# A change to a kernel

A Trainium2 kernel in raw Bass. Each change is traced through the code before it is run; then its result is given, and at the end why.

## The inputs

From the reference program:

~~~python
D_MODEL = 1024
BATCH = 1
SEQ = 512
DEPTH = 2
DEC_BATCH = 1
DEC_SEQ = 64
PAST_LEN = 512
CHUNK = 64
CONV_WIDTH = 3
D_CONV = D_MODEL
N_HEADS = 8
QK_NOPE = 128
QK_ROPE = 64
QK_DIM = QK_NOPE + QK_ROPE
V_DIM = D_MODEL // N_HEADS
Q_LORA = 384
KV_LORA = 256
D_FF = 4 * D_MODEL
ROPE_THETA = 10000.0
EPS = 1e-6
Q_BLOCK = 128
SM_SCALE = QK_DIM ** -0.5
NEG_INF = -1e30
OFF_C = D_CONV
OFF_X = 2 * D_CONV
OFF_Q = 3 * D_CONV
OFF_KV = OFF_Q + Q_LORA
OFF_PE = OFF_KV + KV_LORA
OFF_GA = OFF_PE + QK_ROPE
OFF_GB = OFF_GA + D_MODEL
D_IN = OFF_GB + D_MODEL
kernel_name = "hybrid_shortconv_mla_stream_step"
_drawn_inputs = setup_inputs
def setup_inputs(seed: int = 0) -> dict:
    key = jax.random.key(seed)
    ks = jax.random.split(key, 24)
    f32 = jnp.float32
    def nrm(k, shape, scale):
        return jax.random.normal(k, shape, f32) * scale
    def gain(k, n):
        return 1.0 + 0.05 * jax.random.normal(k, (DEPTH, n), f32)
    return {
        "x_prompt": nrm(ks[0], (BATCH, SEQ, D_MODEL), 1.0),
        "x_sample": nrm(ks[1], (DEC_BATCH, DEC_SEQ, D_MODEL), 1.0),
        "cache_ckv": nrm(ks[2], (DEPTH, DEC_BATCH, PAST_LEN, KV_LORA), 1.0),
        "cache_kpe": nrm(ks[3], (DEPTH, DEC_BATCH, PAST_LEN, QK_ROPE), 1.0),
        "state_conv": nrm(ks[4], (DEPTH, DEC_BATCH, CONV_WIDTH - 1, D_CONV), 1.0),
        "w_in": nrm(ks[5], (DEPTH, D_MODEL, D_IN), D_MODEL ** -0.5),
        "conv_w": nrm(ks[6], (DEPTH, CONV_WIDTH, D_CONV), CONV_WIDTH ** -0.5),
        "w_uq": nrm(ks[7], (DEPTH, Q_LORA, N_HEADS * QK_DIM), Q_LORA ** -0.5),
        "w_uk": nrm(ks[8], (DEPTH, KV_LORA, N_HEADS * QK_NOPE), KV_LORA ** -0.5),
        "w_uv": nrm(ks[9], (DEPTH, KV_LORA, N_HEADS * V_DIM), KV_LORA ** -0.5),
        "w_o": nrm(ks[10], (DEPTH, D_MODEL, D_MODEL), D_MODEL ** -0.5),
        "w1": nrm(ks[11], (DEPTH, D_MODEL, D_FF), D_MODEL ** -0.5),
        "w2": nrm(ks[12], (DEPTH, D_FF, D_MODEL), D_FF ** -0.5),
        "g_pre_mix": gain(ks[13], D_MODEL),
        "g_post_mix": gain(ks[14], D_MODEL),
        "g_pre_ffn": gain(ks[15], D_MODEL),
        "g_post_ffn": gain(ks[16], D_MODEL),
        "g_q": gain(ks[17], Q_LORA),
        "g_kv": gain(ks[18], KV_LORA),
    }
def setup_inputs(seed=0):
    import zlib
    import numpy as np
    out = dict(_drawn_inputs(seed))
    spreads = {}
    factors = {'g_q': 8.0}
    for name, (base, spread) in spreads.items():
        noise = np.random.default_rng([zlib.crc32(name.encode()), seed]).standard_normal(out[name].shape)
        drawn = base * np.exp(spread * noise) if base else spread * noise
        out[name] = __import__('jax').numpy.asarray(drawn.astype(out[name].dtype))
    for name, factor in factors.items():
        out[name] = (out[name] * factor).astype(out[name].dtype)
    return out
~~~

## The kernel

This version passes the check below. Parts that the changes do not touch are left out, as marked.

~~~python
from contextlib import ExitStack
import numpy as np
import concourse.bass as bass
from concourse import mybir
F32 = mybir.dt.float32
F32R = mybir.dt.float32r
ALU = mybir.AluOpType
ACT = mybir.ActivationFunctionType
AXX = mybir.AxisListType.X
AXXY = mybir.AxisListType.XY
P = 128
D = 1024
DEPTH = 2
# ... lines 14 to 17 left out
HEADS = 8
# ... lines 19 to 21 left out
DFF = 4 * D
# ... lines 23 to 28 left out
GROUPS = DFF // 512
WARM = 27
N_P1, N_HEAD, N_WO, N_GRP = 6, 5, 8, 4
NB = N_P1 + N_HEAD * HEADS + N_WO + 2 * N_GRP * GROUPS
FIRST_PAIR = 2
# ... lines 34 to 36 left out
SLOT_HD = [1, 2, 3, 0, 4]
# ... lines 38 to 45 left out
def n_w1(g, j):
    return NBC + 4 * (g - FIRST_PAIR) + j if g >= FIRST_PAIR else n_wo(8) + 4 * g + j
# ... lines 48 to 55 left out
def slots_pair(g, p):
    return EARLY if g == 2 or (g, p) == (GROUPS - 1, 1) else LATE
# ... lines 58 to 61 left out
def ffn_loads():
# ... lines 63 to 66 left out
    for g in range(3, GROUPS - 1):
        order += [("pair", g, 1, 0), ("pair", g, 1, 1)]
        if g < GROUPS - 2:
# ... lines 70 to 73 left out
        if g < GROUPS - 2:
# ... lines 75 to 78 left out
    for block in order:
        if block[0] == "pair":
            s = slots_pair(block[1], block[2])[block[3]]
        else:
            s = (slot_w1 if block[0] == "w1" else slot_w2)(block[1], block[2])
        uses[s] += 1
        use_of[block] = uses[s]
# ... lines 86 to 90 left out
    return USE_OF["w2", g, j]
def pair_landed(L, g, p, i):
# ... lines 93 to 98 stand in the diff
WO_A = [R3 + m for m in range(8)]
WO_B = [R3 + m for m in range(8, 16)]
# ... lines 101 to 112 left out
def r_pair(g, p, i):
    return R5 + 7 * pair_no(0, g, p) + i
# ... lines 115 to 123 left out
STEPS = GROUPS - 2
# ... lines 125 to 156 left out
def square_slots():
    slots, users = {}, {}
# ... lines 159 to 163 left out
        slots[value] = len(used) % n, used[-n] if len(used) >= n else None
        used.append(value)
    return slots
SQ_SLOTS = square_slots()
# ... lines 168 to 185 left out
class Plan:
    def __init__(self, nc, ctx):
# ... lines 188 to 191 left out
        def semaphore(name):
            return ctx.enter_context(nc.semaphore(name))
# ... lines 194 to 223 left out
        self.ring_full = semaphore("ring_full")
        self.ring_free = semaphore("ring_free")
        self.w2_full = semaphore("w2_full")
        self.w2_free = semaphore("w2_free")
        self.ones_made = semaphore("ones_made")
        self.sum_hi = semaphore("sum_hi")
# ... lines 230 to 301 left out
        self.f_hi = semaphore("f_hi")
        self.f_lo = semaphore("f_lo")
# ... lines 304 to 310 stand in the diff
        self.pair_lo = semaphore("pair_lo")
        self.latents_stored = semaphore("latents_stored")
# ... lines 313 to 316 left out
        self.slots = [self.slot0, self.slot1, self.slot2, self.slot3, self.slot4, self.slot5, self.slot6, self.slot7]
        self.x_landed = [self.x_landed0, self.x_landed1, self.x_landed2, self.x_landed3,
                         self.x_landed4, self.x_landed5, self.x_landed6, self.x_landed7]
    def memory(self):
# ... lines 321 to 329 left out
        def split(name, shape, raw=False):
# ... lines 331 to 333 left out
            if not raw:
# ... lines 335 to 353 left out
        p1 = mark[0]
# ... lines 355 to 414 left out
        slots = mark[0]
# ... lines 416 to 422 left out
        self.ft, self.ff = put("ft", [P, 2, NH]), put("ff", [P, 2, NH])
# ... lines 424 to 426 left out
        def at(name, offset, shape, dt=F32):
# ... lines 428 to 437 left out
        self.u1, self.u2 = at("pair_u1", sums + tile + row, [P, NH]), at("pair_u2", sums + tile + 2 * row, [P, NH])
        assert p1 + 3 * tile + 3 * row <= shared and sums + tile + 3 * row <= slots
        assert small_at + 3 * tile <= clear
    def mixed(self, t, k):
        lo, raw = (self.ml[t], self.mraw[t]) if t < 3 or k < 3 else (self.ml_end, self.mraw_end)
# ... lines 443 to 448 left out
    def half_slot(self, s, i):
        cs = slice(512 * i, 512 * (i + 1))
        hi, lo, raw = self.slot(s)
        return hi[:, cs], lo[:, cs], raw[:, cs]
    def slot(self, s):
        if s < 5:
            return self.wh[:, s, :], self.wl[:, s, :], self.wraw[:, s, :]
        return self.w8h[:, s - 5, :], self.w8l[:, s - 5, :], self.w8raw[:, s - 5, :]
# ... lines 457 to 462 left out
def full(L, idx):
    return L * RING + (idx + 1)
# ... lines 465 to 468 left out
def w2_filled(L, g, k):
    return L * W2N + (16 * w2_step(g) + k + 1)
# ... lines 471 to 499 left out
def f_ready(L, g, half):
    return f_at(L, g, half, 2 if g >= FIRST_PAIR and half == 1 else 3)
# ... lines 502 to 515 left out
class Own:
    def __init__(self, dve, sem, base):
        self.dve, self.sem, self.base, self.n = dve, sem, base, 0
    def step(self, ins):
        ins.then_inc(self.sem, 1)
        self.n += 1
    def wait(self, back=0):
# ... lines 523 to 526 left out
def program(nc, x_in, consts, tables, blocks, small, uv, cache_t, cache_n, cache_pe,
            x_out, kv_out, kpe_out, conv_out):
    with ExitStack() as ctx:
# ... lines 530 to 536 stand in the diff
def loads(nc, block, pl, x_in, consts, tables, blocks, small, uv, cache_t, cache_n, cache_pe, x_out):
    @block.sync
    def _(sp):
        def slot_load(L, n, s):
            sp.dma_start(pl.slot(s)[2], blocks[L * NB + n]).then_inc(pl.slots[s], 16)
        def x_load(i, half):
            two = slice(2 * i, 2 * i + 2)
            sp.dma_start(pl.x[:, two, cols(half)], x_in[:, two, cols(half)]).then_inc(pl.x_landed[4 * half + i], 16)
        def even_small(L, p):
            both = small[L * 5 + p]
            values = pl.sraw[:, SV:SPE].rearrange("p (c h d) -> p c h d", c=CC, h=2)
            sp.dma_start(pl.sraw[:, 0:SKT], both[:, 0:UV]).then_inc(pl.small_landed, 16)
            sp.dma_start(pl.sraw[:, SKT:SV], both[:, UKT:UPE]).then_inc(pl.small_landed, 16)
            for h in range(2):
                of_h = both[:, SWE * h + UV:SWE * h + UKT].rearrange("p (c d) -> p c d", c=CC)
                sp.dma_start(values[:, :, h, :], of_h).then_inc(pl.small_landed, 16)
            sp.dma_start(pl.sraw[:, SPE:SME], both[:, UPE:SWE]).then_inc(pl.small_landed, 16)
        def odd_small(L, p):
            of_h = small[L * 5 + p][:, SWE:SWE + SWO]
            sp.dma_start(pl.sraw[:, 0:SKT], of_h[:, 0:UV]).then_inc(pl.small_landed, 16)
            sp.dma_start(pl.sraw[:, SKT:SMO], of_h[:, UKT:UPE]).then_inc(pl.small_landed, 16)
        first = pl.slot(SLOT_P1[0])[2]
        sp.dma_start(pl.consts[:, C_EPS:], consts[:, C_EPS:]).then_inc(pl.consts_landed, 16)
        x_load(0, 0)
        sp.dma_start(first[:, 0:512], blocks[0][:, 0:512]).then_inc(pl.first_landed, 16)
        x_load(1, 0)
        sp.dma_start(first[:, 512:1024], blocks[0][:, 512:1024]).then_inc(pl.slots[SLOT_P1[0]], 16)
# ... lines 564 to 567 left out
        sp.dma_start(pl.consts[:, 0:C_EPS], consts[:, 0:C_EPS]).then_inc(pl.ones_landed, 16)
# ... lines 569 to 573 left out
        for L in range(DEPTH):
            if L > 0:
                for b, j in ((0, 0), (1, 0), (2, 1), (3, 2), (4, 2), (5, 3)):
                    sp.wait_ge(pl.w2_full, w2_block_done(L - 1, GROUPS - 1, j))
                    slot_load(L, b, SLOT_P1[b])
                sp.wait_ge(pl.s_valued, L * 4)
# ... lines 580 to 582 left out
            sp.wait_ge(pl.row_sum, 2 * L + 1)
            sp.dma_start(pl.cos[:, :], tables[0]).then_inc(pl.tables_landed, 16)
            sp.dma_start(pl.sin[:, :], tables[1]).then_inc(pl.tables_landed, 16)
            for i, b in ((2, 0), (1, 2), (4, 4)):
                sp.wait_ge(pl.ring_full, full(L, r_p1(1, b)))
                slot_load(L, n_head(0, i), SLOT_HD[i])
            for p in range(HEADS // 2):
                for e in range(2):
                    for i in range(N_HEAD):
                        if i == 2:
                            sp.wait_ge(pl.absorbed, L * HEADS + p * 2 + (e + 1))
                            if e == 0:
                                odd_small(L, p)
                            elif p < HEADS // 2 - 1:
                                even_small(L, p + 1)
                            else:
                                sp.dma_start(pl.sraw[:, 0:SMV], small[L * 5 + HEADS // 2][:, 0:SMV]) \
                                    .then_inc(pl.small_landed, 16)
                        if p * 2 + e == HEADS - 1 and i == 2:
                            sp.dma_start(pl.ctraw[:, :, 0:PAST], cache_t[L]).then_inc(pl.cache_landed, 16)
                            for rows in (slice(0, ROPE), slice(ROPE, P)):
                                sp.dma_start(pl.kcraw[rows, 0:PAST], cache_pe[L]).then_inc(pl.cache_landed, 16)
                            sp.wait_ge(pl.scored, (L + 1) * HEADS * KT)
                            sp.dma_start(pl.naraw[:, :, :], cache_n[L]).then_inc(pl.nat_landed, 16)
                        sp.wait_ge(pl.ring_full, p * 20 + full(L, r_hd(e, i, 1)))
                        sp.dma_start(pl.slot(SLOT_HD[i])[2], blocks[L * NB + p * 10 + (n_head(e + 1, i))]) \
                            .then_inc(pl.slots[SLOT_HD[i]], 16)
            sp.wait_ge(pl.merged, L * HEADS + HEADS)
            for m in range(5, 8):
                slot_load(L, n_wo(m), SLOT_WO[m])
            sp.wait_ge(pl.s_valued, L * 4 + 2)
            sp.dma_start(pl.sraw[:, 0:SMV], uv[L]).then_inc(pl.small_landed, 16)
            def after_w1(g, j):
                sp.wait_ge(pl.ring_full, full(L, r_w1(g, 1, j)))
            def after_w2(g, j):
                sp.wait_ge(pl.w2_full, w2_block_done(L, g, j))
            def after_pair(g, p, i):
                sp.wait_ge(pl.ring_full, full(L, r_pair(g, p, i)))
            def w1_load(g, j):
                slot_load(L, n_w1(g, j), slot_w1(g, j))
# ... lines 623 to 629 stand in the diff
                    w1_load(g, j)
            for g in range(2):
                for j in range(4):
                    after_w1(g, j)
# ... lines 634 to 647 stand in the diff
            w2_load(2, 1)
            after_pair(2, 1, 6)
# ... lines 650 to 673 stand in the diff
            w2_load(7, 0)
            after_pair(7, 0, 6)
            w2_load(6, 1)
            w2_load(6, 2)
            after_pair(7, 1, 4)
            w2_load(7, 1)
            w2_load(6, 3)
            after_pair(7, 1, 6)
            w2_load(7, 2)
            w2_load(7, 3)
        sp.wait_ge(pl.x_new, x_new(DEPTH - 1, "post_a", KC - 1))
        sp.dma_start(x_out[:, :, cols(0)], pl.x[:, :, cols(0)]).then_inc(pl.x_stored, 16)
        for i, (m0, m1) in enumerate(TAIL_MOVED):
# ... lines 687 to 695 stand in the diff
        pool.sem_inc(pl.pv_read, 1)
        def key_rope(L, half):
            cs, n = cols(half), 2 * L + half
            pool.wait_ge(pl.key_swapped, n + 1)
            if half == 1:
                pool.wait_ge(pl.key_roped, n)
            nc.gpsimd.tensor_tensor(pl.rope1_t[:, :], pl.kpe[:, cs], pl.cos[:, cs], ALU.mult) \
                .then_inc(pl.key_turned, 1)
            nc.gpsimd.tensor_tensor(pl.rope1_s[:, half, :], pl.rope1_s[:, half, :], pl.sin[:, cs], ALU.mult) \
                .then_inc(pl.key_turned, 1)
            pool.wait_ge(pl.key_turned, 3 * n + 2)
            nc.gpsimd.tensor_tensor(pl.rope1_t[:, :], pl.rope1_t[:, :], pl.rope1_s[:, half, :], ALU.add) \
                .then_inc(pl.key_turned, 1)
            pool.wait_ge(pl.key_turned, 3 * n + 3)
            pool.wait_ge(pl.rooted, root(L, ("rx_a", "rx_b")[half]))
            nc.gpsimd.tensor_tensor(pl.kpe[:, cs], pl.rope1_t[:, :], pl.rx[:, cs], ALU.mult) \
                .then_inc(pl.key_roped, 1)
        for L in range(DEPTH):
# ... lines 714 to 719 stand in the diff
                .then_inc(pl.tail_moved, 1)
def scalar_engine(nc, block, pl, x_in, x_out, kv_out, kpe_out, conv_out):
    act = nc.scalar
    @block.scalar
    def _(eng):
        def weight_hi(L, n, s, use):
            eng.wait_ge(pl.slots[s], (L * SLOT_USES[s] + use) * 16)
            hi, _, raw = pl.slot(s)
            act.activation(hi, raw, ACT.Copy).then_inc(pl.weights_hi, 1)
# ... lines 729 to 736 left out
        def square_of(src, value, slot, first):
            if value in SQ_SLOTS:
                _, last_user = SQ_SLOTS[value]
                if last_user:
                    eng.wait_ge(pl.summed, last_user + 2)
                act.activation(slot, src, ACT.Square).then_inc(pl.squared, 1)
# ... lines 743 to 752 left out
        def ring_root(dst, L, idx):
            eng.wait_ge(pl.ring_full, full(L, idx))
# ... lines 755 to 770 left out
        def next_norm(L, name, m, half, col, new, part=None):
# ... lines 772 to 792 left out
        hi, _, raw = pl.slot(SLOT_P1[0])
        eng.wait_ge(pl.first_landed, 16)
        act.activation(hi[:, 0:512], raw[:, 0:512], ACT.Copy).then_inc(pl.first_hi, 1)
        first_hi(2)
        first_hi(3)
        eng.wait_ge(pl.slots[SLOT_P1[0]], 16)
        act.activation(hi[:, 512:1024], raw[:, 512:1024], ACT.Copy).then_inc(pl.weights_hi, 1)
        for m in range(4, KC):
            first_hi(m)
        hi, _, raw = pl.slot(SLOT_P1[1])
# ... lines 803 to 810 left out
        for L in range(DEPTH):
# ... lines 812 to 902 left out
            for p in range(HEADS // 2):
                for e in range(2):
# ... lines 905 to 908 left out
                    def next_weight(i):
# ... lines 910 to 912 left out
                        hi, _, raw = pl.slot(s)
# ... lines 914 to 1079 left out
            def w2_hi(g, j):
                weight_hi(L, n_w2(g, j), slot_w2(g, j), use_w2(g, j))
# ... lines 1082 to 1088 left out
            def hidden_hi(g, half, j):
# ... lines 1090 to 1093 left out
                ft = pl.ft[:, j % 2, :]
                act.activation(ft, pl.ring[:, bank(L, idx), 0:NH], ACT.Relu).then_inc(pl.ring_free, 1)
                eng.wait_ge(pl.ring_free, freed(L, idx))
                act.activation(pl.fh[:, g % 2, j, cols(half)], ft, ACT.Square).then_inc(pl.f_hi, 1)
# ... lines 1098 to 1139 left out
            def mix_hi(out, src, made):
                eng.wait_ge(pl.mix_made, 21 * L + made)
# ... lines 1142 to 1145 left out
            def pair_f(g, p, i, read):
                which, half = PAIR_TILES[i]
                j, ft, ff = 2 * p + which, pl.ft[:, i % 2, :], pl.ff[:, i % 2, :]
                eng.wait_ge(pl.ring_free, freed(L, r_pair(g, p, read)))
                eng.wait_ge(pl.f_lo, f_at(L, g, half, j) - 2)
                act.activation(ft, ft, ACT.Relu).then_inc(pl.pair_relu, 1)
                eng.wait_ge(pl.pair_relu, 4 * pair_no(L, g, p) + i + 1)
                act.activation(ff, ft, ACT.Square).then_inc(pl.pair_square, 1)
                act.activation(pl.f_tile(g, j, half)[0], ft, ACT.Square).then_inc(pl.f_hi, 1)
# ... lines 1155 to 1162 left out
            def first_copy(g, p):
                eng.wait_ge(pl.ring_full, full(L, r_pair(g, p, 0)))
                eng.wait_ge(pl.ring_free, freed(L, r_pair(g, p, -1)))
                act.activation(pl.u1[:, :], pl.ring[:, bank(L, r_pair(g, p, 0)), 0:NH], ACT.Copy) \
                    .then_inc(pl.ring_free, 1)
            def block_hi(g, p):
                s = slots_pair(g, p)[0]
                eng.wait_ge(pl.slots[s], pair_landed(L, g, p, 0))
                act.activation(pl.slot(s)[0], pl.slot(s)[2], ACT.Copy).then_inc(pl.pair_hi, 1)
            def half_hi(g, p):
                s = slots_pair(g, p)[1]
# ... lines 1174 to 1188 stand in the diff
            normed_hi(4, 0, 17)
            mix_hi(pl.mh[1][:, :, :], pl.mraw[1][:, :, :], 18)
            mix_hi(pl.mh[2][:, :, :], pl.mraw[2][:, :, :], 19)
            mix_hi(pl.mh[3][:, 0:3, :], pl.mraw[3][:, :, :], 20)
# ... lines 1193 to 1199 stand in the diff
            pair_c21(2, 0)
# ... lines 1201 to 1218 stand in the diff
            w2_hi(2, 1)
            w2_hi(2, 2)
            block_hi(3, 1)
            pair_c21(3, 0)
            pair_c22(3, 0)
            pair_c12(3, 0)
# ... lines 1225 to 1231 stand in the diff
                    block_hi(g, 1)
                    pair_c21(g, 0)
# ... lines 1234 to 1242 stand in the diff
                    w2_hi(g, 1)
                block_hi(g + 1, 0)
                pair_c21(g, 1)
# ... lines 1246 to 1264 stand in the diff
            w2_hi(6, 1)
            w2_hi(6, 2)
# ... lines 1267 to 1269 left out
            w2_hi(7, 1)
            w2_hi(6, 3)
            w2_hi(7, 2)
            w2_hi(7, 3)
            def post_square(half, m):
                eng.wait_ge(pl.w2_free, w2_freed(L, GROUPS - 1, 8 * half + m))
# ... lines 1276 to 1320 left out
    at = SUM_AT[name]
# ... lines 1322 to 1324 left out
    at = (0, 128, 512, 1024)[t]
# ... lines 1326 to 1333 left out
    at = 512 * (t % 2)
# ... lines 1335 to 1338 left out
    at = 512 * (half + (1 - e))
    return pl.att[:, at:at + NH]
def value_tiles(pl, two):
    at = (1536, 0)[two]
# ... lines 1343 to 1345 left out
def vector_engine(nc, block, pl):
    dve = nc.vector
    @block.vector
    def _(eng):
        def minus(out, a, hi):
            return dve.tensor_tensor(out, a, hi.bitcast(F32), ALU.subtract)
        def weight_lo(L, n, s):
            eng.wait_ge(pl.weights_hi, L * NBC + (n + 1))
            hi, lo, raw = pl.slot(s)
# ... lines 1355 to 1363 left out
        def residual(own, half, post, pre, value, between=None):
# ... lines 1365 to 1377 left out
        def add(value, ss, sq):
# ... lines 1379 to 1407 left out
        def first_part(b, k, sem):
            hi, lo, raw = pl.slot(SLOT_P1[b])
# ... lines 1410 to 1429 left out
        own = Own(eng, pl.dve_own, 0)
        for L in range(DEPTH):
# ... lines 1432 to 1559 left out
            for p in range(HEADS // 2):
                for e in range(2):
# ... lines 1562 to 1571 left out
                    def next_weight(i):
                        n = n_head(e, 4) if i == 0 else n_head(e + 1, i - 1)
                        eng.wait_ge(pl.weights_hi, L * NBC + p * 10 + (n + 1))
                        hi, lo, raw = pl.slot(SLOT_HD[4 if i == 0 else i - 1])
# ... lines 1576 to 1847 left out
            def hidden01(g, half, j):
                ft, ff = pl.ft[:, j % 2, :], pl.ff[:, j % 2, :]
                eng.wait_ge(pl.ring_free, freed(L, r_w1(g, half, j)))
                dve.tensor_tensor(ff, ft, ft, ALU.mult).then_inc(pl.f_made, 1)
# ... lines 1852 to 1854 left out
            def ff_factor(half, name):
                dst = pl.rx2[:, cols(half)]
                eng.wait_ge(pl.sum_full, sum_at(L, name))
                dve.tensor_scalar(dst, sum_tile(pl, name), 1.0 / D, EPS, ALU.mult, ALU.add).then_inc(pl.ff_read, 1)
# ... lines 1859 to 1862 left out
            def w2_out(g, k):
                m, half = w2_place(g, k)
                eng.wait_ge(pl.w2_full, w2_filled(L, g, k))
                src, dst = pl.att[:, 512 * (k % 4):512 * (k % 4) + NH], pl.my[:, m, cols(half)]
                if g == 0:
                    dve.tensor_tensor(dst, src, pl.rx2[:, cols(half)], ALU.mult).then_inc(pl.w2_free, 1)
                else:
                    dve.tensor_tensor(dst, src, dst, ALU.add).then_inc(pl.w2_free, 1)
# ... lines 1871 to 1912 left out
            def normed_x(k0, half):
                cs = cols(half)
                eng.wait_ge(pl.rooted, root(L, ("ff_a", "ff_b")[half]))
                for k in range(k0, k0 + 4):
                    dve.scalar_tensor_tensor(out=pl.xlraw[:, k, cs], in0=pl.x[:, k, cs], scalar=pl.gain(L, G_FF + k),
                                             in1=pl.rx[:, cs], op0=ALU.mult, op1=ALU.mult).then_inc(pl.mix_made, 1)
            def x_raw(k0, half, n=4):
                return pl.xlraw[:, k0:k0 + n, cols(half)]
            def difference(out, a, b, made):
                eng.wait_ge(pl.mix_made, 21 * L + made)
                dve.tensor_tensor(out, a, b, ALU.subtract).then_inc(pl.mix_made, 1)
            def mix_lo(out, raw, high, made, hi):
                eng.wait_ge(pl.mix_made, 21 * L + made)
                eng.wait_ge(pl.mix_hi, 8 * L + hi)
                minus(out, raw, high).then_inc(pl.mix_lo, 1)
# ... lines 1928 to 1969 stand in the diff
                eng.wait_ge(pl.ring_full, full(L, r_pair(g, p, i)))
            def ring_read(g, p, i):
                eng.wait_ge(pl.ring_free, freed(L, r_pair(g, p, i)))
            def f_done(g, p, i):
                which, half = PAIR_TILES[i]
                j = 2 * p + which
                eng.wait_ge(pl.pair_square, 4 * pair_no(L, g, p) + i + 1)
# ... lines 1977 to 1979 left out
            def pair_c11(g, p):
                ring_ready(g, p, 1)
                ring_read(g, p, 0)
# ... lines 1983 to 1989 stand in the diff
                dve.tensor_tensor(pl.u2[:, :], pl.u1[:, :], ring_of(g, p, 3), ALU.add).then_inc(pl.ring_free, 1)
# ... lines 1991 to 2002 stand in the diff
                dve.tensor_tensor(pl.ft[:, 1, :], pl.u1[:, :], ring_of(g, p, 6), ALU.add).then_inc(pl.ring_free, 1)
            def pair_out(g, p, w2_g, w2_j):
                if w2_g < GROUPS - 2:
# ... lines 2006 to 2010 left out
                if w2_g < GROUPS - 2:
                    w2_lo(w2_g, w2_j + 1)
                pair_c21(g, p)
                pair_c22(g, p)
# ... lines 2015 to 2035 stand in the diff
            w2_out(0, 1)
            difference(pl.mraw[0][:, :, :], x_raw(0, 1), x_raw(0, 0), 8)
            normed_x(4, 1)
            w2_out(0, 2)
            normed_x(4, 0)
            w2_out(0, 3)
            difference(pl.mraw[1][:, :, :], x_raw(4, 1), pl.mraw[0][:, :, :], 13)
            w2_out(0, 4)
            difference(pl.mraw[2][:, :, :], x_raw(4, 1), x_raw(0, 1), 13)
            normed_lo(0, 0, 9, 1)
            w2_out(0, 5)
            difference(pl.mraw[3][:, :, :], x_raw(4, 0, 3), pl.mraw[1][:, 0:3, :], 18)
            difference(pl.mraw_end[:, :, :], x_raw(7, 0, 1), pl.mraw[1][:, 3:4, :], 18)
            w2_out(0, 6)
# ... lines 2050 to 2066 stand in the diff
            mix_lo(pl.ml_end[:, :, :], pl.mraw_end[:, :, :], pl.mh[3][:, 3:4, :], 21, 8)
            pair_c11(2, 0)
# ... lines 2069 to 2071 left out
            pair_u2(2, 0)
            pair_c21(2, 0)
# ... lines 2074 to 2107 stand in the diff
            w2_lo(2, 0)
            pair_u1(3, 0)
# ... lines 2110 to 2121 left out
            for g in range(4, GROUPS - 1):
                pair_out(g, 0, g - 1, 2)
# ... lines 2124 to 2145 stand in the diff
            w2_lo(7, 0)
            pair_u1(7, 1)
# ... lines 2148 to 2158 left out
            def last_out(half, m):
                w2_out(GROUPS - 1, 8 * half + m)
# ... lines 2161 to 2207 left out
def tensor_engine(nc, block, pl):
# ... lines 2209 to 2223 left out
    def _(eng):
# ... lines 2225 to 2250 left out
        for _ in range(WARM):
            pe.matmul(pl.ring[:, 3, 0:NH], pl.clear[:, 0:P], pl.clear[:, P:P + NH], start=True, stop=True)
        for L in range(DEPTH):
            def block_half(at, idx, s, half, weight=None, x_ready=None, k0=0, k1=KC):
# ... lines 2255 to 2258 left out
                hi, lo, _ = pl.slot(s)
# ... lines 2260 to 2267 left out
            def blocks_together(half, todo, x_ready, after=None):
                def part(idx, s, k0, k1):
                    hi, lo, _ = pl.slot(s)
# ... lines 2271 to 2497 left out
            def w1(g, half, j, ready=None):
                weight = lo_made(L, n_w1(g, j)) if half == 0 else None
                block_half(0, r_w1(g, half, j), slot_w1(g, j), half, weight, ready)
            def w2_part(out, g, m, half, first, last):
# ... lines 2502 to 2505 left out
                hi, lo, _ = pl.slot(slot_w2(g, m // 2))
# ... lines 2507 to 2514 left out
            def w2_blocks(g, two):
                for k in range(8 * two, 8 * two + 8):
# ... lines 2517 to 2525 stand in the diff
                    return lambda k: pl.mixed(t, k)[0:2]
                def product(i, weight, x_of):
                    eng.wait_ge(pl.ring_free, may_fill(L, r_pair(g, p, i)))
                    out = pl.ring[:, bank(L, r_pair(g, p, i)), 0:NH]
                    hi, lo, _ = weight
                    for k in range(4):
                        w = slice(k * P, (k + 1) * P)
# ... lines 2533 to 2551 stand in the diff
                out = w2_bank(g, k)
                w2_part(out, g, m, half, True, False)
                w2_part(out, g + 1, m, half, False, True).then_inc(pl.w2_full, 1)
# ... lines 2555 to 2611 left out
def kernel(x_prompt, x_sample, cache_ckv, cache_kpe, state_conv, w_in, conv_w, w_uq, w_uk, w_uv, w_o, w1, w2,
# ... lines 2613 to 2625 left out
    for L in range(DEPTH):
        at = C_GAIN + L * NG
# ... lines 2628 to 2639 left out
    blocks = np.zeros((DEPTH * NB + 1, P, 1024), np.float32)
    def block(n, w):
        blocks[n] = per_feature(w).reshape(P, 1024)
# ... lines 2643 to 2647 left out
    for L in range(DEPTH):
# ... lines 2649 to 2665 left out
    for L in range(DEPTH):
# ... lines 2667 to 2702 left out
~~~

## The check

Each version is built for the chip and then run in the instruction-level simulator with its race detector on. The run must end, and the outputs must be finite and agree with the reference within bounds. A version can fail by a data race, a semaphore race, a deadlock, NaN or inf, wrong values, a read of memory that it has not written, or a refusal by the build. The simulator fills memory that was never written with NaN and refuses most reads of bytes that still belong to an earlier tile.

## Change 1, to the kernel above

~~~diff
--- before.py
+++ after.py
@@ -93,6 +93,8 @@
     return 16 * (L * SLOT_USES[slots_pair(g, p)[i]] + USE_OF["pair", g, p, i])
 def pair_no(L, g, p):
     return L * PAIRS + 2 * (g - FIRST_PAIR) + p
+def based(L, g, p):
+    return 16 * (pair_no(L, g, p) + 1)
 P1_ORDER = [(half, b) for half in range(2) for b in range(6)]
 HD0 = len(P1_ORDER)
 R3 = HD0 + 10 * HEADS
@@ -304,7 +306,13 @@
         self.mix_made = semaphore("mix_made")
         self.mix_hi = semaphore("mix_hi")
         self.mix_lo = semaphore("mix_lo")
-        self.pair_sum = semaphore("pair_sum")
+        self.left_based = semaphore("left_based")
+        self.left_first = semaphore("left_first")
+        self.sum1_based = semaphore("sum1_based")
+        self.sum4_based = semaphore("sum4_based")
+        self.sum1_made = semaphore("sum1_made")
+        self.sum2_made = semaphore("sum2_made")
+        self.sum4_made = semaphore("sum4_made")
         self.pair_relu = semaphore("pair_relu")
         self.pair_square = semaphore("pair_square")
         self.pair_hi = semaphore("pair_hi")
@@ -530,7 +538,7 @@
         pl = Plan(nc, ctx)
         block = ctx.enter_context(nc.Block())
         loads(nc, block, pl, x_in, consts, tables, blocks, small, uv, cache_t, cache_n, cache_pe, x_out)
-        key_rotation(nc, block, pl)
+        rotation_and_sums(nc, block, pl, blocks)
         scalar_engine(nc, block, pl, x_in, x_out, kv_out, kpe_out, conv_out)
         vector_engine(nc, block, pl)
         tensor_engine(nc, block, pl)
@@ -623,7 +631,34 @@
             def w2_load(g, j):
                 slot_load(L, n_w2(g, j), slot_w2(g, j))
             def pair_load(g, p, i):
-                slot_load(L, n_w1(g, 2 * p + i), slots_pair(g, p)[i])
+                s = slots_pair(g, p)[i]
+                if i == 0:
+                    slot_load(L, n_w1(g, 2 * p), s)
+                else:
+                    sp.dma_start(pl.half_slot(s, 1)[2], quarter(g, 2 * p + 1, 1)).then_inc(pl.slots[s], 16)
+            def quarter(g, j, k):
+                return blocks[L * NB + n_w1(g, j)][:, 512 * k:512 * (k + 1)]
+            def left_base(g, p):
+                left = pl.slot(slots_pair(g, p)[2])[2].rearrange("p (b k) -> p b k", b=2)
+                a11 = quarter(g, 2 * p, 0).unsqueeze(1).broadcast_to([P, 2, 512])
+                sp.dma_start(left, a11).then_inc(pl.left_based, 16)
+            def sum1_base(g, p):
+                sp.dma_start(pl.half_slot(slots_pair(g, p)[3], 0)[2], quarter(g, 2 * p + 1, 0)) \
+                    .then_inc(pl.sum1_based, 16)
+            def sum4_base(g, p):
+                sp.dma_start(pl.half_slot(slots_pair(g, p)[3], 1)[2], quarter(g, 2 * p, 1)) \
+                    .then_inc(pl.sum4_based, 16)
+            def next_couple(g, p, g1, p1):
+                after_pair(g, p, 1)
+                pair_load(g1, p1, 0)
+                after_pair(g, p, 3)
+                left_base(g1, p1)
+                after_pair(g, p, 4)
+                pair_load(g1, p1, 1)
+                after_pair(g, p, 5)
+                sum1_base(g1, p1)
+                after_pair(g, p, 6)
+                sum4_base(g1, p1)
             for g in range(2):
                 for j in range(4):
                     sp.wait_ge(pl.ring_full, full(L, WO_B[4 * g + j]))
@@ -634,14 +669,18 @@
                     w2_load(g, j)
             after_w2(0, 0)
             pair_load(2, 0, 0)
+            left_base(2, 0)
             after_w2(0, 1)
             pair_load(2, 0, 1)
-            after_pair(2, 0, 1)
-            pair_load(2, 1, 0)
-            after_pair(2, 0, 4)
-            pair_load(2, 1, 1)
+            sum1_base(2, 0)
+            sum4_base(2, 0)
+            next_couple(2, 0, 2, 1)
             pair_load(3, 0, 0)
             pair_load(3, 0, 1)
+            after_w2(0, 3)
+            left_base(3, 0)
+            sum1_base(3, 0)
+            sum4_base(3, 0)
             after_pair(2, 1, 1)
             w2_load(2, 0)
             after_pair(2, 1, 4)
@@ -650,24 +689,25 @@
             w2_load(2, 2)
             w2_load(2, 3)
             for g in range(3, GROUPS - 1):
-                after_pair(g, 0, 1)
-                pair_load(g, 1, 0)
-                after_pair(g, 0, 4)
-                pair_load(g, 1, 1)
+                next_couple(g, 0, g, 1)
                 for j in range(2):
                     after_w2(g - 1, j)
                     if g < GROUPS - 2:
                         w2_load(g, j)
                     else:
                         pair_load(g + 1, 1, j)
-                after_pair(g, 1, 1)
-                pair_load(g + 1, 0, 0)
-                after_pair(g, 1, 4)
-                pair_load(g + 1, 0, 1)
+                next_couple(g, 1, g + 1, 0)
+                after_w2(g - 1, 2)
                 if g < GROUPS - 2:
-                    for j in range(2, 4):
-                        after_w2(g - 1, j)
-                        w2_load(g, j)
+                    w2_load(g, 2)
+                else:
+                    left_base(g + 1, 1)
+                after_w2(g - 1, 3)
+                if g < GROUPS - 2:
+                    w2_load(g, 3)
+                else:
+                    sum1_base(g + 1, 1)
+                    sum4_base(g + 1, 1)
             after_pair(7, 0, 1)
             w2_load(6, 0)
             after_pair(7, 0, 4)
@@ -687,9 +727,24 @@
             sp.wait_ge(pl.tail_moved, i + 1)
             sp.dma_start(x_out[:, m0:m1, cols(1)], pl.x[:, m0:m1, cols(1)]).then_inc(pl.x_stored, 16)
         sp.wait_ge(pl.x_stored, 16 * (1 + len(TAIL_MOVED) + len(TAIL_ADDED)))
-def key_rotation(nc, block, pl):
+def rotation_and_sums(nc, block, pl, blocks):
     @block.gpsimd
     def _(pool):
+        def weight_sums(L, g, p):
+            s, at = slots_pair(g, p), based(L, g, p)
+            a21, a22 = (blocks[L * NB + n_w1(g, 2 * p + 1)][:, 512 * k:512 * (k + 1)] for k in range(2))
+            left, sum2 = pl.slot(s[2])[2], pl.half_slot(s[2], 0)[2]
+            sum1, sum4 = (pl.half_slot(s[3], k)[2] for k in range(2))
+            pool.wait_ge(pl.left_based, at)
+            pool.dma_start(left.rearrange("p (b k) -> p b k", b=2), a21.unsqueeze(1).broadcast_to([P, 2, 512]),
+                           accum_op=ALU.add).then_inc(pl.left_first, 16)
+            pool.wait_ge(pl.sum1_based, at)
+            pool.dma_start(sum1, a22, accum_op=ALU.add).then_inc(pl.sum1_made, 16)
+            pool.wait_ge(pl.left_first, at)
+            pool.dma_start(sum2, a22, accum_op=ALU.add).then_inc(pl.sum2_made, 16)
+            pool.wait_ge(pl.sum2_made, at)
+            pool.wait_ge(pl.sum4_based, at)
+            pool.dma_start(sum4, sum2, accum_op=ALU.add).then_inc(pl.sum4_made, 16)
         pool.sem_inc(pl.ring_free, 4)
         pool.sem_inc(pl.w2_free, 4)
         pool.sem_inc(pl.summed, 2)
@@ -714,6 +769,9 @@
             pool.wait_ge(pl.tables_landed, L * 32 + 32)
             key_rope(L, 0)
             key_rope(L, 1)
+            for g in range(FIRST_PAIR, GROUPS):
+                for p in range(2):
+                    weight_sums(L, g, p)
         for i, (m0, m1) in enumerate(TAIL_MOVED):
             pool.wait_ge(pl.tail_factored, i + 1)
             nc.gpsimd.tensor_tensor(pl.x[:, m0:m1, cols(1)], pl.x[:, m0:m1, cols(1)], pl.last[:, m0:m1, :], ALU.add) \
@@ -1174,15 +1232,15 @@
                 hi, _, raw = pl.half_slot(s, 1)
                 eng.wait_ge(pl.slots[s], pair_landed(L, g, p, 1))
                 act.activation(hi, raw, ACT.Copy).then_inc(pl.pair_hi, 1)
-            def sum_hi(g, p, made, i, k):
-                hi, _, raw = pl.half_slot(slots_pair(g, p)[i], k)
-                eng.wait_ge(pl.pair_sum, 4 * pair_no(L, g, p) + made)
+            def left_hi(g, p):
+                hi, _, raw = pl.slot(slots_pair(g, p)[2])
+                eng.wait_ge(pl.sum2_made, based(L, g, p))
                 act.activation(hi, raw, ACT.Copy).then_inc(pl.pair_hi, 1)
-            def sums_hi(g, p):
-                sum_hi(g, p, 1, 2, 0)
-                sum_hi(g, p, 2, 3, 0)
-                sum_hi(g, p, 3, 2, 1)
-                sum_hi(g, p, 4, 3, 1)
+            def right_hi(g, p):
+                hi, _, raw = pl.slot(slots_pair(g, p)[3])
+                eng.wait_ge(pl.sum1_made, based(L, g, p))
+                eng.wait_ge(pl.sum4_made, based(L, g, p))
+                act.activation(hi, raw, ACT.Copy).then_inc(pl.pair_hi, 1)
             normed_hi(0, 0, 4)
             mix_hi(pl.mh[0][:, :, :], pl.mraw[0][:, :, :], 9)
             normed_hi(4, 1, 13)
@@ -1193,7 +1251,8 @@
             mix_hi(pl.mh[3][:, 3:4, :], pl.mraw_end[:, :, :], 21)
             block_hi(2, 0)
             half_hi(2, 0)
-            sums_hi(2, 0)
+            left_hi(2, 0)
+            right_hi(2, 0)
             first_copy(2, 0)
             pair_c11(2, 0)
             block_hi(2, 1)
@@ -1201,18 +1260,17 @@
             pair_c22(2, 0)
             pair_c12(2, 0)
             half_hi(2, 1)
-            sums_hi(2, 1)
             block_hi(3, 0)
             half_hi(3, 0)
-            sum_hi(3, 0, 1, 2, 0)
+            left_hi(2, 1)
+            right_hi(2, 1)
             first_copy(2, 1)
-            sum_hi(3, 0, 2, 3, 0)
-            sum_hi(3, 0, 3, 2, 1)
-            sum_hi(3, 0, 4, 3, 1)
             pair_c11(2, 1)
             pair_c21(2, 1)
+            left_hi(3, 0)
             pair_c22(2, 1)
             pair_c12(2, 1)
+            right_hi(3, 0)
             first_copy(3, 0)
             w2_hi(2, 0)
             pair_c11(3, 0)
@@ -1225,7 +1283,6 @@
             w2_hi(2, 3)
             for g in range(3, GROUPS - 1):
                 if g > 3:
-                    w2_hi(g - 1, 2)
                     first_copy(g, 0)
                     pair_c11(g, 0)
                     w2_hi(g - 1, 3)
@@ -1234,9 +1291,10 @@
                     pair_c22(g, 0)
                     pair_c12(g, 0)
                 half_hi(g, 1)
-                sums_hi(g, 1)
                 if g < GROUPS - 2:
                     w2_hi(g, 0)
+                left_hi(g, 1)
+                right_hi(g, 1)
                 first_copy(g, 1)
                 pair_c11(g, 1)
                 if g < GROUPS - 2:
@@ -1246,19 +1304,20 @@
                 pair_c22(g, 1)
                 pair_c12(g, 1)
                 half_hi(g + 1, 0)
-                sums_hi(g + 1, 0)
+                if g < GROUPS - 2:
+                    w2_hi(g, 2)
+                left_hi(g + 1, 0)
+                right_hi(g + 1, 0)
             block_hi(7, 1)
             half_hi(7, 1)
-            sum_hi(7, 1, 1, 2, 0)
             first_copy(7, 0)
-            sum_hi(7, 1, 2, 3, 0)
-            sum_hi(7, 1, 3, 2, 1)
-            sum_hi(7, 1, 4, 3, 1)
             pair_c11(7, 0)
             w2_hi(6, 0)
             pair_c21(7, 0)
+            left_hi(7, 1)
             pair_c22(7, 0)
             pair_c12(7, 0)
+            right_hi(7, 1)
             first_copy(7, 1)
             w2_hi(7, 0)
             pair_c11(7, 1)
@@ -1928,42 +1987,18 @@
             def normed_lo(k0, half, made, hi):
                 at = (slice(0, P), slice(k0, k0 + 4), cols(half))
                 mix_lo(pl.xl[at], pl.xlraw[at], pl.xh[at], made, hi)
-            def pair_sums(g, p):
-                n, s = 4 * pair_no(L, g, p), slots_pair(g, p)
-                a11, a12, a21, a22 = (pl.half_slot(s[i], k)[2] for i in range(2) for k in range(2))
-                s1, s2, s3, s4 = (pl.half_slot(s[i], k)[2] for i in range(2, 4) for k in range(2))
-                eng.wait_ge(pl.slots[s[0]], pair_landed(L, g, p, 0))
-                eng.wait_ge(pl.slots[s[1]], pair_landed(L, g, p, 1))
-                if (g, p) == (2, 0):
-                    eng.wait_ge(pl.w2_full, w2_filled(L, 0, 7))
-                elif (g, p) == (3, 0):
-                    eng.wait_ge(pl.w2_full, w2_filled(L, 0, 15))
-                elif (g, p) == (GROUPS - 1, 1):
-                    eng.wait_ge(pl.w2_full, w2_filled(L, GROUPS - 3, 15))
-                else:
-                    eng.wait_ge(pl.ring_full, full(L, r_pair(g, p, -1)))
-                dve.tensor_tensor(s1, a21, a22, ALU.add).then_inc(pl.pair_sum, 1)
-                dve.tensor_tensor(s3, a11, a21, ALU.subtract).then_inc(pl.pair_sum, 1)
-                eng.wait_ge(pl.pair_sum, n + 1)
-                dve.tensor_tensor(s2, s1, a11, ALU.subtract).then_inc(pl.pair_sum, 1)
-                eng.wait_ge(pl.pair_sum, n + 3)
-                dve.tensor_tensor(s4, a12, s2, ALU.subtract).then_inc(pl.pair_sum, 1)
-            def pair_lo(g, p, views, hi, made):
-                eng.wait_ge(pl.pair_hi, 6 * pair_no(L, g, p) + hi)
-                eng.wait_ge(pl.pair_sum, 4 * pair_no(L, g, p) + made)
+            def pair_lo(g, p, views, hi):
+                eng.wait_ge(pl.pair_hi, 4 * pair_no(L, g, p) + hi)
                 minus(views[1], views[2], views[0]).then_inc(pl.pair_lo, 1)
-            def lo_a22(g, p):
-                pair_lo(g, p, pl.half_slot(slots_pair(g, p)[1], 1), 2, 1)
-            def lo_s3(g, p):
-                pair_lo(g, p, pl.half_slot(slots_pair(g, p)[3], 0), 4, 2)
-            def lo_a11(g, p):
-                pair_lo(g, p, pl.half_slot(slots_pair(g, p)[0], 0), 1, 3)
-            def lo_s12(g, p):
-                pair_lo(g, p, pl.slot(slots_pair(g, p)[2]), 5, 4)
-            def lo_a12(g, p):
-                pair_lo(g, p, pl.half_slot(slots_pair(g, p)[0], 1), 1, 4)
-            def lo_s4(g, p):
-                pair_lo(g, p, pl.half_slot(slots_pair(g, p)[3], 1), 6, 4)
+            def block_lo(g, p):
+                pair_lo(g, p, pl.slot(slots_pair(g, p)[0]), 1)
+            def half_lo(g, p):
+                pair_lo(g, p, pl.half_slot(slots_pair(g, p)[1], 1), 2)
+            def left_lo(g, p):
+                eng.wait_ge(pl.sum4_made, based(L, g, p))
+                pair_lo(g, p, pl.slot(slots_pair(g, p)[2]), 3)
+            def right_lo(g, p):
+                pair_lo(g, p, pl.slot(slots_pair(g, p)[3]), 4)
             def ring_of(g, p, i):
                 return pl.ring[:, bank(L, r_pair(g, p, i)), 0:NH]
             def ring_ready(g, p, i):
@@ -1983,7 +2018,7 @@
                 dve.tensor_tensor(pl.ft[:, 0, :], pl.u1[:, :], ring_of(g, p, 1), ALU.add).then_inc(pl.ring_free, 1)
             def pair_u1(g, p):
                 ring_ready(g, p, 2)
-                dve.tensor_tensor(pl.u1[:, :], pl.u1[:, :], ring_of(g, p, 2), ALU.add).then_inc(pl.ring_free, 1)
+                dve.tensor_tensor(pl.u1[:, :], pl.u1[:, :], ring_of(g, p, 2), ALU.subtract).then_inc(pl.ring_free, 1)
             def pair_u2(g, p):
                 ring_ready(g, p, 3)
                 ring_read(g, p, 2)
@@ -1991,12 +2026,12 @@
             def pair_c21(g, p):
                 ring_ready(g, p, 4)
                 ring_read(g, p, 3)
-                dve.tensor_tensor(pl.ft[:, 1, :], pl.u2[:, :], ring_of(g, p, 4), ALU.add).then_inc(pl.ring_free, 1)
+                dve.tensor_tensor(pl.ft[:, 1, :], ring_of(g, p, 4), pl.u2[:, :], ALU.subtract).then_inc(pl.ring_free, 1)
             def pair_c22(g, p):
                 ring_ready(g, p, 5)
-                own.step(dve.tensor_tensor(pl.ft[:, 0, :], pl.u2[:, :], ring_of(g, p, 5), ALU.add))
+                own.step(dve.tensor_tensor(pl.ft[:, 0, :], ring_of(g, p, 5), pl.u2[:, :], ALU.subtract))
                 own.wait()
-                dve.tensor_tensor(pl.u1[:, :], pl.u1[:, :], ring_of(g, p, 5), ALU.add).then_inc(pl.ring_free, 1)
+                dve.tensor_tensor(pl.u1[:, :], pl.u1[:, :], ring_of(g, p, 5), ALU.subtract).then_inc(pl.ring_free, 1)
             def pair_c12(g, p):
                 ring_ready(g, p, 6)
                 ring_read(g, p, 5)
@@ -2015,21 +2050,17 @@
                 f_done(g, p, 1)
                 pair_c12(g, p)
             def outs_and_lo(g, k0, g0, p0, g1, p1):
-                pair_sums(g1, p1)
                 f_done(g0, p0, 2)
                 w2_out(g, k0)
                 f_done(g0, p0, 3)
                 w2_out(g, k0 + 1)
-                lo_a22(g1, p1)
-                lo_s3(g1, p1)
+                block_lo(g1, p1)
                 w2_out(g, k0 + 2)
-                lo_a11(g1, p1)
-                lo_s12(g1, p1)
-                w2_out(g, k0 + 3)
-                lo_a12(g1, p1)
-                lo_s4(g1, p1)
-                for k in range(k0 + 4, k0 + 8):
+                half_lo(g1, p1)
+                for k in range(k0 + 3, k0 + 8):
                     w2_out(g, k)
+                left_lo(g1, p1)
+                right_lo(g1, p1)
             w2_out(0, 0)
             normed_x(0, 0)
             normed_x(0, 1)
@@ -2050,17 +2081,14 @@
             normed_lo(4, 0, 21, 4)
             w2_out(0, 7)
             mix_lo(pl.ml[1][:, :, :], pl.mraw[1][:, :, :], pl.mh[1][:, :, :], 21, 5)
-            pair_sums(2, 0)
             w2_out(0, 8)
             mix_lo(pl.ml[2][:, :, :], pl.mraw[2][:, :, :], pl.mh[2][:, :, :], 19, 6)
-            lo_a22(2, 0)
+            block_lo(2, 0)
             w2_out(0, 9)
-            lo_s3(2, 0)
-            lo_a11(2, 0)
-            lo_s12(2, 0)
+            half_lo(2, 0)
+            left_lo(2, 0)
             w2_out(0, 10)
-            lo_a12(2, 0)
-            lo_s4(2, 0)
+            right_lo(2, 0)
             mix_lo(pl.ml[0][:, :, :], pl.mraw[0][:, :, :], pl.mh[0][:, :, :], 18, 2)
             w2_out(0, 11)
             mix_lo(pl.ml[3][:, :, :], pl.mraw[3][:, :, :], pl.mh[3][:, 0:3, :], 20, 7)
@@ -2074,34 +2102,28 @@
             pair_c22(2, 0)
             f_done(2, 0, 1)
             pair_c12(2, 0)
-            pair_sums(2, 1)
             f_done(2, 0, 2)
             w2_out(0, 12)
             f_done(2, 0, 3)
-            lo_a22(2, 1)
-            lo_s3(2, 1)
+            block_lo(2, 1)
             w2_out(0, 13)
-            lo_a11(2, 1)
-            lo_s12(2, 1)
-            lo_a12(2, 1)
+            half_lo(2, 1)
             w2_out(0, 14)
-            lo_s4(2, 1)
             w2_out(0, 15)
-            pair_sums(3, 0)
-            lo_a22(3, 0)
+            left_lo(2, 1)
+            right_lo(2, 1)
             pair_c11(2, 1)
-            lo_s3(3, 0)
-            lo_a11(3, 0)
+            block_lo(3, 0)
             pair_u1(2, 1)
-            lo_s12(3, 0)
-            lo_a12(3, 0)
+            half_lo(3, 0)
             pair_u2(2, 1)
-            lo_s4(3, 0)
             f_done(2, 1, 0)
             pair_c21(2, 1)
             pair_c22(2, 1)
             f_done(2, 1, 1)
             pair_c12(2, 1)
+            left_lo(3, 0)
+            right_lo(3, 0)
             f_done(2, 1, 2)
             f_done(2, 1, 3)
             pair_c11(3, 0)
@@ -2124,22 +2146,19 @@
                 outs_and_lo(g - 1, 0, g, 0, g, 1)
                 pair_out(g, 1, g, 0)
                 outs_and_lo(g - 1, 8, g, 1, g + 1, 0)
-            pair_sums(7, 1)
-            lo_a22(7, 1)
+            block_lo(7, 1)
             pair_c11(7, 0)
-            lo_s3(7, 1)
-            lo_a11(7, 1)
+            half_lo(7, 1)
             pair_u1(7, 0)
-            lo_s12(7, 1)
-            lo_a12(7, 1)
             pair_u2(7, 0)
-            lo_s4(7, 1)
             f_done(7, 0, 0)
             pair_c21(7, 0)
             pair_c22(7, 0)
             f_done(7, 0, 1)
             w2_lo(6, 0)
             pair_c12(7, 0)
+            left_lo(7, 1)
+            right_lo(7, 1)
             f_done(7, 0, 2)
             f_done(7, 0, 3)
             pair_c11(7, 1)
@@ -2517,9 +2536,9 @@
                     m, half = w2_place(g, k)
                     w2_part(w2_bank(g, k), g, m, half, True, True).then_inc(pl.w2_full, 1)
             def pair(g, p):
-                s, n = slots_pair(g, p), 6 * pair_no(L, g, p)
+                s, n = slots_pair(g, p), 4 * pair_no(L, g, p)
                 a11, a12, _, a22 = (pl.half_slot(s[i], k) for i in range(2) for k in range(2))
-                s1, s2, s3, s4 = (pl.half_slot(s[i], k) for i in range(2, 4) for k in range(2))
+                s2, s3, s1, s4 = (pl.half_slot(s[i], k) for i in range(2, 4) for k in range(2))
                 def x_at(k0, half):
                     return lambda k: rows_of(xs, ALL, k0 + k, cols(half))
                 def mixed(t):
@@ -2533,19 +2552,19 @@
                         ins = mm3(pe, out, (hi[:, w], lo[:, w]), x_of(k), k == 0, k == 3)
                     ins.then_inc(pl.ring_full, 1)
                 eng.wait_ge(pl.mix_lo, 8 * L + 2)
-                eng.wait_ge(pl.pair_lo, n + 3)
+                eng.wait_ge(pl.pair_lo, n + 1)
                 product(0, a11, x_at(0, 0))
-                eng.wait_ge(pl.pair_lo, n + 5)
                 product(1, a12, x_at(4, 0))
                 eng.wait_ge(pl.mix_lo, 8 * L + 3)
+                eng.wait_ge(pl.pair_lo, n + 3)
                 product(2, s2, mixed(1))
                 eng.wait_ge(pl.mix_lo, 8 * L + 4)
                 product(3, s3, mixed(2))
                 eng.wait_ge(pl.mix_lo, 8 * L + 7)
                 product(4, a22, mixed(3))
+                eng.wait_ge(pl.pair_lo, n + 4)
                 product(5, s1, mixed(0))
                 eng.wait_ge(pl.mix_lo, 8 * L + 8)
-                eng.wait_ge(pl.pair_lo, n + 6)
                 product(6, s4, x_at(4, 1))
             def w2_two(g, k):
                 m, half = w2_place(g, k)
~~~

### Trace

1. Hunks in the diff's order.
- `based(L,g,p)` gives 16·(pair_no+1).
- `pair_sum` goes. Seven semaphores replace it: `left_based`, `left_first`, `sum1_based`, `sum4_based`, `sum1_made`, `sum2_made`, `sum4_made`.
- `rotation_and_sums` takes `blocks`.
- SP: `pair_load` loads a whole block or only half 1. `left_base`, `sum1_base`, `sum4_base`, `next_couple` are new, with calls at (2,0), (2,1), (3,0), the loop and (7,1).
- Pool: `weight_sums` issues four accumulating DMAs per couple into slots s[2], s[3].
- ACT: `left_hi`, `right_hi` replace four half copies. `pair_hi` now counts 4 per couple, and the order changes.
- - DVE: `pair_sums` goes, there are four lo steps, and signs change in u1, c21, c22.
- PE: views and `pair_lo` thresholds change.

2. Algebra. The left raw starts as [a11, a11], gains a21 in both halves, then a22 in half 0. So half 0 = a11+a21+a22 and half 1 = a11+a21. Right half 0 = a21+a22, and half 1 = a12 + half 0 of left. The old sums were s1=a21+a22, s2=s1-a11, s3=a11-a21, s4=a12-s2. Putting -a21, -a22 into the old scheme gives s1=-sum1, s2=-sum2, s3=a11+a21, s4=a12+sum2. Then U1=P0-P2, U2=U1+P3, C12=U1-P5+P6, and the negated rows give C21=P4-U2 and C22=P5-U2. The new lines do exactly that: `pl.u1 ... ring_of(g, p, 2), ALU.subtract`, `ring_of(g, p, 4), pl.u2`, `ring_of(g, p, 5), pl.u2`. PE unpacks `s2, s3, s1, s4`, which matches the new placement. Values agree.

3. Operands. `accum_op` on `pool.dma_start` is a SWDGE accumulate, which the Trainium skill's page "DMA: Bandwidth & Descriptors" ties to GpSimd. The source broadcast repeats the source only, and each destination element is named once. a22 goes to half 1 of s[1], which is what `half_hi` and `half_lo` read; half 0 of s[1] is no longer read. All is written before being read.

4. Do the accumulates overlap one another? `left_first` waits `left_based`. `sum2` waits `left_first`. `sum4` waits `sum2_made` and `sum4_based`. The sum1 accumulate waits `sum1_based`. Each read-modify-write follows a full wait. Could the next `left_base` overwrite sum2 while the sum4 DMA reads it? `left_lo` waits `sum4_made`, product 2 waits `pair_lo` n+3, and SP waits `after_pair(g, p, 3)`. Closed by those waits.

5. Slot reuse by `next_couple(2,0,2,1)`: s[0] after products 0 and 1, left after product 3, a22 after 4, sum1 after 5, sum4 after 6. Each follows the last product that reads the matching half, and hi/lo writes follow the landing. Which slots EARLY and LATE name is left out, so the first fills after `after_w2(0, 0)` cannot be settled from the printed lines.

6. Base semaphores in layer 0. The numbers are (2,0)=0, (2,1)=1, (3,0)=2, so the Pool waits are 16, 32, 48. Can DMAs for couples 1 and 2 be in flight together? SP issues, in order: `after_pair(g, p, 6)`, `sum4_base(2,1)`, `pair_load(3, 0, 0)`, `pair_load(3, 0, 1)`, `after_w2(0, 3)`, `left_base(3, 0)`, `sum1_base(3, 0)`, `sum4_base(3, 0)`. The only wait between the two `sum4_based` DMAs is `w2_full` for group 0 block 3. Does that depend on couple 1's bases? DVE consumes `w2_out(0, 12)` to `w2_out(0, 15)` before `left_lo(2, 1)`, and `left_lo(2, 1)` is its first step that needs (2,1)'s sums. Group 0's w2 products need nothing of them.

7. So `sum4_base(2,1)` need not have landed when `sum4_base(3,0)` is issued. The count stands at 16, each DMA adds 16 from its engines, and `pool.wait_ge(pl.sum4_based, 32)` can be met by a mixture. The skill's DMA page warns of this: two DMAs in flight sharing one semaphore let a wait pass before the first has landed, and one issuing engine gives no FIFO completion. `sum1_based` and `left_based` have the same gap. The kernel elsewhere separates such increments, for instance `first_landed` from `pl.slots[SLOT_P1[0]]` and `ones_landed` from `consts_landed`. Finding: a semaphore race.

8. Middle trip, g=4: `next_couple(4,0,4,1)` then `next_couple(4,1,5,0)`. The second left base follows product 3 of (4,1), which needed (4,1)'s sums. Closed there. At g=6, `next_couple(6,1,7,0)` is followed by `after_w2(5, 2)`, `left_base(7,1)`, `after_w2(5, 3)`, `sum1_base(7,1)`, `sum4_base(7,1)`. On DVE `outs_and_lo(5, 8, 6, 1, 7, 0)` puts `left_lo(7,0)` after all eight outputs, so the same gap returns.

9. `pair_hi` counts on ACT. (2,0) gives 1 to 4. Then `block_hi(2, 1)`=5, `half_hi(2, 1)`=6, `block_hi(3, 0)`=7, `half_hi(3, 0)`=8, `left_hi(2, 1)`=9, `right_hi(2, 1)`=10, `left_hi(3, 0)`=11, `right_hi(3, 0)`=12. DVE `left_lo(2, 1)` waits 4·1+3=7 and `right_lo(2, 1)` waits 8. Both are met by couple (3,0)'s copies, before `left_hi(2, 1)` writes the hi half that `minus` reads. The other wait, `sum4_made`, orders Pool's DMA with DVE, not ACT's copy. So a data race exists too.

10. The same count elsewhere: `block_hi(3, 1)`=13 matches, the loop keeps block, half, left, right in order, and `block_hi(7, 1)`, `half_hi(7, 1)` follow `right_hi(7,0)`. Only (2,1) is out of step. `pair_lo` on DVE runs block, half, left, right per couple, so the PE thresholds n+1, n+3, n+4 hold.

11. Deadlock? Pool takes couples in order and SP issues the bases in that order. ACT's `half_hi(3, 0)` before `left_hi(2, 1)` needs a load issued after (2,0)'s product 6, which does not need (2,1). No cycle appears.

12. Weighing. Both faults lie in the code's order, whatever the timing. The Pool waits at 32 come before `left_lo(2, 1)`, because that step needs `sum4_made`, which follows `sum4_based`; the base DMAs of (3,0) likely come before it too. The semaphore race is therefore likely met first, with the unordered read in `left_lo(2, 1)` just behind it. The forecast is a semaphore race, with a data race as the close alternative.

Verdict before the run: it fails with a semaphore race (chance of passing: 3 in 100).

### Result

The version failed with a semaphore race.

~~~text
SemaphoreRace: SP (I-366) increments semaphore 213:left_based from 32 to 48 and is not ordered after Pool (I-885)'s wait for it >= 32, which can be met by SP (I-356) (incremented it to 32) and also by this update: on hardware the wait may pass after either.
~~~

## Trying a fix

Step 7: SP I-356 is `left_base(2, 1)` (to 32), I-366 `left_base(3, 0)` (to 48), I-885 Pool's couple-1 wait. Every base needs its predecessor landed; `sum1_made` and `sum4_made` get the same on Pool. Step 9's `pair_hi` order is mended too.

~~~diff
--- before.py
+++ after.py
@@ -640,11 +640,14 @@
                 return blocks[L * NB + n_w1(g, j)][:, 512 * k:512 * (k + 1)]
             def left_base(g, p):
+                sp.wait_ge(pl.left_based, based(L, g, p) - 16)
                 left = pl.slot(slots_pair(g, p)[2])[2].rearrange("p (b k) -> p b k", b=2)
                 a11 = quarter(g, 2 * p, 0).unsqueeze(1).broadcast_to([P, 2, 512])
                 sp.dma_start(left, a11).then_inc(pl.left_based, 16)
             def sum1_base(g, p):
+                sp.wait_ge(pl.sum1_based, based(L, g, p) - 16)
                 sp.dma_start(pl.half_slot(slots_pair(g, p)[3], 0)[2], quarter(g, 2 * p + 1, 0)) \
                     .then_inc(pl.sum1_based, 16)
             def sum4_base(g, p):
+                sp.wait_ge(pl.sum4_based, based(L, g, p) - 16)
                 sp.dma_start(pl.half_slot(slots_pair(g, p)[3], 1)[2], quarter(g, 2 * p, 1)) \
                     .then_inc(pl.sum4_based, 16)
@@ -740,4 +743,5 @@
                            accum_op=ALU.add).then_inc(pl.left_first, 16)
             pool.wait_ge(pl.sum1_based, at)
+            pool.wait_ge(pl.sum1_made, at - 16)
             pool.dma_start(sum1, a22, accum_op=ALU.add).then_inc(pl.sum1_made, 16)
             pool.wait_ge(pl.left_first, at)
@@ -745,4 +749,5 @@
             pool.wait_ge(pl.sum2_made, at)
             pool.wait_ge(pl.sum4_based, at)
+            pool.wait_ge(pl.sum4_made, at - 16)
             pool.dma_start(sum4, sum2, accum_op=ALU.add).then_inc(pl.sum4_made, 16)
         pool.sem_inc(pl.ring_free, 4)
@@ -1261,8 +1266,8 @@
             pair_c12(2, 0)
             half_hi(2, 1)
+            left_hi(2, 1)
+            right_hi(2, 1)
             block_hi(3, 0)
             half_hi(3, 0)
-            left_hi(2, 1)
-            right_hi(2, 1)
             first_copy(2, 1)
             pair_c11(2, 1)
~~~

Each new increment now follows the increments that the earlier wait counted, across couples and layers. Every added wait names a DMA already issued, so it adds no cycle. The reordered copies give (2,1) counts 5 to 8 and (3,0) counts 9 to 12, matching DVE. The remaining risk is a slot freed too late for an early base, since the slot tables are left out; a pass is likely. Chance of passing: 80 in 100.

The patched version passed the check.

The pass confirms the three base waits, the two Pool waits and the reordered copies together; none was tested alone, and the patched version was not run on a chip. It cures the fault: an increment now follows those an earlier wait counted. "Every base needs its predecessor landed" is too wide: by step 8, product order already closes the regular loop's cases. Lost is overlap between successive base copies on one semaphore; the change stays.

## Why change 1 failed

The deciding rule: among DMAs that raise one semaphore, an increment that a wait did not count is safe when ordered after that wait or after the increments it counted; otherwise it can fill the count. The Trainium skill's DMA page gives the reason: early engine completions of a later DMA can fill the count. Before the change `pair_sums` made the sums on DVE, with no base DMAs. On a chip the accumulate could start before (2,1)'s base had landed and lose data (not run).

The trace in hindsight. Steps 6 and 7 decided it, working on `sum4_based`; the message names `left_based`. Step 4 looks at overlap of bytes. Its "Each read-modify-write follows a full wait" is false for (2,1): by step 7 the waits for its bases could be met before those bases had landed. Step 10 is false in "Only (2,1) is out of step": block and half of (3,0) are copies 7 and 8, while their lo steps wait for 9 and 10, late but harmless. The first run settles the missing order for `left_based` at (2,1) and (3,0). It stopped there, so the gap at (7,1) in step 8 and step 9's wait of 7 against copy 9 were not reported by any run; the gap at (7,1) also leans on left-out PE order and `w2_block_done`. In the patched version `left_hi(2, 1)` precedes `block_hi(3, 0)` and is copy 7.

To carry over. When several DMAs in turn raise one counted semaphore, check for each wait that every DMA which it did not count is issued only after that wait has passed, or after the DMAs that it counted have landed, above all where loads are prefetched outside the regular loop.
